# A change to a kernel

A Trainium2 kernel in raw Bass. Each change is traced through the code before it is run; then its result is given, and at the end why.

## The inputs

From the reference program:

~~~python
D_MODEL = 1024
BATCH = 1
SEQ = 256
DEPTH = 1
N_META = 16
DN_HEADS = 4
DN_HEAD_DIM = 128
DN_WIDTH = DN_HEADS * DN_HEAD_DIM
DN_CONV = 4
DN_CHUNK = 64
SB_HEADS = 8
SB_HEAD_DIM = 64
SB_WIDTH = SB_HEADS * SB_HEAD_DIM
SB_BLOCK = 128
N_BRANCH = 2
IN_COLS = 4 * DN_WIDTH + 2 * DN_HEADS + 3 * SB_WIDTH + N_BRANCH * D_MODEL
SPLIT_POINTS = [3 * DN_WIDTH, 4 * DN_WIDTH, 4 * DN_WIDTH + DN_HEADS, 4 * DN_WIDTH + 2 * DN_HEADS,
                4 * DN_WIDTH + 2 * DN_HEADS + 3 * SB_WIDTH]
COL_DN_V0 = 2 * DN_WIDTH
COL_SB_V0 = 4 * DN_WIDTH + 2 * DN_HEADS + 2 * SB_WIDTH
N_GROUPS = 4
EXPERTS_PER_GROUP = 8
TOP_K_IN_GROUP = 2
EXPERT_FF = 256
DEEPNORM_ALPHA = (2.0 * DEPTH) ** 0.25
DEEPNORM_BETA = (8.0 * DEPTH) ** -0.25
LN_EPS = 1e-5
RMS_EPS = 1e-6
DEPTH_2 = 2
N_MIXERS = 3
N_HEADS = 8
HEAD_DIM = D_MODEL // N_HEADS
ROT_DIM = HEAD_DIM // 4
ROPE_THETA = 500000.0
MOBA_BLOCK = 256
MOBA_TOPK = 3
Q_CHUNK = 16
POOL_WINDOWS = (2, 4, 8, 16)
CONV_WIDTH = 3
def setup_inputs(seed=0):
    out = dict(first_inputs(seed))
    for name, value in second_inputs(seed + 1).items():
        if name != "x":
            out[name + "_2"] = value
    return out
def setup_inputs(seed=0):
    import zlib
    import numpy as np
    out = dict(_drawn_inputs(seed))
    spreads = {}
    factors = {'b_gate': 8.0,
     'dn_norm_g': 7.009,
     'router_group_b': 8.0,
     'router_expert_b': 8.0,
     'norm_mix_2': 4.647,
     'norm_final_2': 22.976,
     'norm_mlp_2': 7.479,
     'pool_scale_2': 8.0}
    for name, (base, spread) in spreads.items():
        noise = np.random.default_rng([zlib.crc32(name.encode()), seed]).standard_normal(out[name].shape)
        drawn = base * np.exp(spread * noise) if base else spread * noise
        out[name] = __import__('jax').numpy.asarray(drawn.astype(out[name].dtype))
    for name, factor in factors.items():
        out[name] = (out[name] * factor).astype(out[name].dtype)
    return out
~~~

## The kernel

This version passes the check below. Parts that the changes do not touch are left out, as marked.

~~~python
import math
import numpy as np
import concourse.bass as bass
from concourse import mybir
F32 = mybir.dt.float32
F32R = mybir.dt.float32r
I32 = mybir.dt.int32
ALU = mybir.AluOpType
ACT = mybir.ActivationFunctionType
AX = mybir.AxisListType
P = 128
D = 1024
KD = D // P
SEQ = 256
NT = SEQ // P
META = 16
# ... lines 17 to 29 left out
CAP = 32
QUADS = NG * NE * CAP // P
PAIR = 2 * P
# ... lines 33 to 55 left out
def const_layout():
    at, out = 0, {}
# ... lines 58 to 61 left out
def shape_constants():
    lay, width = const_layout()
# ... lines 64 to 92 left out
def build(nc, t):
    lay, const_w = const_layout()
    mm, tr = nc.tensor.matmul, nc.tensor.transpose
    act = nc.scalar.activation
    tt, ts, stt = nc.vector.tensor_tensor, nc.vector.tensor_scalar, nc.vector.scalar_tensor_tensor
# ... lines 98 to 106 left out
    def S(name):
        if name not in named:
            named[name] = nc.alloc_semaphore(name)
        return named[name]
# ... lines 111 to 117 left out
    B = [nc.alloc_psum_tensor(f"bank{i}", [P, 512], F32)[:, :] for i in range(8)]
    ring = sb("ring", [P, SLOTS, UNIT])
    cst = sb("cst", [P, const_w])
    params = sb("params", [P, 4, D])
    X0 = sb("X0", [P, NT, D])
    X1 = sb("X1", [P, 2 * NT, D])
# ... lines 124 to 126 left out
    mv = sb("mv", [P, 3, 2])
# ... lines 128 to 135 left out
    def sm(cols):
        a = taken["small"]
        taken["small"] += cols
        assert taken["small"] <= 480
        return small[:, a:a + cols]
    def C(name, rows=P, cols=None):
        a, w = lay[name]
        return cst[0:rows, a:a + (cols or w)]
    def cube(ap, c):
        return ap.rearrange("p (c i) -> p c i", c=c)
# ... lines 146 to 193 left out
    sel = cube(reg(NT * PAIR), NT)
# ... lines 195 to 206 left out
    sl, sl2, oh1, oh2, e8, cmb, both = [cube(reg(2 * NE), 2) for _ in range(7)]
    picked, member, weight = [reg(2 * 32).rearrange("p (t g e) -> p t g e", t=2, g=NG) for _ in range(3)]
    outside, rank, tmp = [cube(reg(2 * 32), 2) for _ in range(3)]
    counts, over, pick = reg(32), reg(32), reg(32)
# ... lines 211 to 241 left out
    slot_g, slot_b = sm(KD), sm(KD)
    first_const = P + sum(SMALL.values())
    dng = sb("dng", [P, P])
    alog, dtb = sm(DN_H), sm(DN_H)
    ba = cube(sm(24), 3)
    be, ge, gt, gu = cube(sm(12), 3), cube(sm(12), 3), cube(sm(12), 3), cube(sm(12), 3)
    G, BE, DEC, ED, KF, CD, NBE, DL = [sm(NM) for _ in range(8)]
# ... lines 249 to 257 stand in the diff
        return w[k0 * P:(k0 + nk) * P, c0:c0 + nc_].rearrange("(k p) n -> p k n", p=P)
    def wide(w, c0, n=512, nk=KD, k0=0):
# ... lines 260 to 278 left out
    SPILLED = QUADS
# ... lines 280 to 314 left out
    def total(s_, main, per, c):
        return c if s_ is None else s_ * per + (main + c)
# ... lines 317 to 320 left out
    def up_count(s_, q):
        return total(s_, FIRST, MOE_UNITS, moe_unit(s_, q) + (4 if q < SPILLED else 1))
    def down_count(s_, q):
        return up_count(s_, q) + (2 if q < SPILLED else 1)
    def gather_index(s_, p, b):
        if s_ is not None:
            return 4 * p + b
        return b if p == 0 else 4 * p + 6 + b
# ... lines 329 to 334 stand in the diff
        unit(wide(t["attn_w_qkv_2"][0], 512 * i), "qkv", 2 * i + 2)
    for i in range(2):
# ... lines 337 to 375 left out
    def halves(name, n):
        return C(name).unsqueeze(1).broadcast_to([P, n, HW])
# ... lines 378 to 380 left out
        return PARTS if lv < META_LEVELS else PARTS[0:2]
    def inverse_count(lv, i=-1):
# ... lines 383 to 388 stand in the diff
    @block.sync
    def _(sp):
        def load(u, wait=True):
            if u >= SLOTS and wait:
                sp.wait_ge(S(freed[u - SLOTS][0]), freed[u - SLOTS][1])
            for a, k, src in units[u]:
                n = src.shape[2]
                sp.dma_start(slot(u)[:, a:a + k * n].rearrange("p (k n) -> p k n", k=k), src).then_inc(S(f"landed{u % SLOTS}"), 16)
        sp.dma_start(cst[:, 0:first_const], t["consts"][:, 0:first_const]).then_inc(S("cst_in"), 16)
        for i in range(NT):
            sp.dma_start(X0[:, i, :], t["x"][0, i * P:(i + 1) * P, :]).then_inc(S(f"x{i}_in"), 16)
        sp.dma_start(xmeta[:, :], t["meta_tokens"]).then_inc(S("meta_in"), 16)
        load(0)
        load(1)
        sp.dma_start(cst[:, first_const:], t["consts"][:, first_const:]).then_inc(S("squares_in"), 16)
        for u in range(2, U_TWO):
            load(u)
        def moe_load(s_, j, loads):
            if s_ is not None:
                sp.wait_ge(S("moe_unit"), total(s_, FIRST, MOE_UNITS, max(0, j - MOE_SLOTS + 1)))
            elif j >= MOE_SLOTS + 2:
                sp.wait_ge(S("moe_unit"), j - MOE_SLOTS + 1)
            elif j < 2:
                sp.wait_ge(S("mixed"), 4)
            elif j in (6, 7, 8):
                sp.wait_ge(S("mix_psum"), 4)
            elif j == 9:
                sp.wait_ge(S("permuted"), NT)
                sp.wait_ge(S("four_psum"), 8)
            else:
                of = U_TWO - 4 + (2, 3, 4, 5).index(j)
                sp.wait_ge(S(freed[of][0]), freed[of][1])
            for a, src in loads:
                sp.dma_start(moe_slot(s_, j)[:, a // HALF_U, a % HALF_U:a % HALF_U + src.shape[1]], src).then_inc(S(f"moe_in{moe_at(s_, j)}"), 16)
        for j in FIRST_USE:
            moe_load(None, j, moe_loads(j // 6, j % 6))
        for q in ORDER:
            if q == SPILLED:
                sp.wait_ge(S("over_made"), 1)
# ... lines 428 to 432 left out
        with sp.If(flag):
            with sp.Fori(0, PASSES - 1) as s_:
# ... lines 435 to 437 left out
            sp.wait_ge(S("moe_unit"), MOE_UNITS * PASSES + 2)
        for u in range(U_TWO, len(units)):
# ... lines 440 to 449 stand in the diff
            pool.dma_start(dst, src.partition_broadcast(P)).then_inc(S(name), 16)
# ... lines 451 to 467 left out
        line = Line(pool, "pool_line")
# ... lines 469 to 482 left out
        for what, name in ((SP, "sp_made"), (Z, "w_made")):
            pool.wait_ge(S(name), 1 if what is SP else 2)
# ... lines 485 to 498 left out
    def _(pe):
        def keep_going(n, bank=7):
# ... lines 501 to 510 left out
        def turned(b):
            pe.wait_ge(S("turned_act" if b % 2 == 0 else "turned_dve"), (13 if b % 2 == 0 else 9) + b // 2)
        pe.wait_ge(S("cst_in"), 16)
        for _ in range(14):
# ... lines 515 to 521 stand in the diff
            if k >= 4:
                pe.wait_ge(S("xT_act" if k % 2 == 0 else "xT_dve"), k // 2 - 1)
            for src, r, col in [(xmeta[:, :], META, 0), (X0[:, 0, :], P, META), (X0[:, 1, :], P, META + P)]:
# ... lines 525 to 531 left out
                pe.wait_ge(S("gate_out"), n - 3 - GATE0)
        def two_parts(u):
# ... lines 534 to 542 stand in the diff
                    if p_ == 2 and c == 0:
                        pe.wait_ge(S("split_lo"), 2 * u)
# ... lines 545 to 581 left out
        pe.wait_ge(S("wba_in"), 16)
        for i, (a, r) in enumerate([xblk(0), xblk(1), (0, META)]):
# ... lines 584 to 591 stand in the diff
        pe.wait_ge(S("proj_out"), N_FM)
        for c in range(8):
# ... lines 594 to 596 left out
            mm(SSQ_BANK[c % 4][:, 0:L], C("ones"), sq[:, c, :], start=True, stop=True).then_inc(S("ssq_psum"), 1)
# ... lines 598 to 608 left out
        mm(B[5][:, 32:104], C("ones"), row_sums, start=True, stop=True).then_inc(S("dec_psum"), 1)
        pe.wait_ge(S("g_made"), 2)
        pe.wait_ge(S("ba_out"), 3)
# ... lines 612 to 840 left out
        for u in (13, 14):
            for part in range(2):
                h = 2 * (u - 11) + part
                weights_split(h, "split_hi")
                for p_, i in [(p_, i) for p_ in range(3) for i in range(NT)] if part == 0 else [(p_, i) for i in range(NT) for p_ in range(3)]:
                    if p_ == 2 and i == 0:
                        weights_split(h, "split_lo")
                    for kk in range(4):
                        k = 4 * part + kk
                        if u == 13 and p_ < 2 and i == 0 and k % 2 == 0:
                            pe.wait_ge(S(("turned_act", "turned_dve")[p_]), k // 2 + 1)
# ... lines 852 to 858 left out
        for i in range(NT):
            pe.wait_ge(S("res"), i + 1)
# ... lines 861 to 864 left out
        for i in range(NT):
            for k in range(KD):
                if k % 4 == 0:
                    pe.wait_ge(S("xT_act"), 5 + 2 * i + k // 4 + 1)
# ... lines 869 to 882 stand in the diff
        mm(B[4][:, 32:64], C("strict"), of(1), start=True, stop=False)
# ... lines 884 to 896 stand in the diff
                for kk in range(2):
                    at = kk * PAIR + first
                    for i in range(NT):
# ... lines 900 to 906 stand in the diff
                    for i in range(NT):
                        last = mm(B[6 + n][:, c * P:(c + 1) * P], xhatP[:, i, 4 * n + c, :], sel_spill[:, i, :], start=(i == 0), stop=(i == NT - 1))
                last.then_inc(S("xs_psum"), 1)
        def moe_landed(s_, j):
            m = moe_at(s_, j)
            if m >= MOE_SLOTS:
                return pe.wait_ge(S(f"moe_in{m}"), 32)
# ... lines 914 to 919 stand in the diff
            w_ = [moe_slot(s_, j + e).rearrange("p b (k n) -> p b k n", k=KD) for e in range(4)]
            for k in range(KD):
                if q % 2 == 0 and k % 2 == 0:
                    gathered(s_, gather_index(s_, q // 2, k // 2))
                if q == 1 and s_ is None and k % 2 == 0:
                    gathered(None, SECOND + k // 2)
# ... lines 926 to 929 left out
        def up_spill():
# ... lines 931 to 933 left out
            gathered(None, SPILL_AT)
            gathered(None, SPILL_AT + 1)
# ... lines 936 to 938 left out
        def turn_hidden(s_, q):
# ... lines 940 to 946 stand in the diff
            last.then_inc(S("hT_psum"), 1)
        def down_quad(s_, q):
# ... lines 949 to 953 left out
            for half in range(2):
                for k in range(2):
                    for e in range(4):
                        at = slice(CAP * e, CAP * (e + 1))
                        last = mm(B[6 + half][at, :], hTs[:, k * P + CAP * e:k * P + CAP * (e + 1)], w_[e][:, k * D + half * 512:k * D + (half + 1) * 512], start=(k == 0), stop=(k == 1))
            last.then_inc(S("moe_unit"), 2)
        def down_spill():
            pe.wait_ge(S("hT_out"), nth(None, SPILLED))
# ... lines 962 to 977 left out
        def experts(s_, order):
# ... lines 979 to 983 left out
            for n, q in enumerate(order):
# ... lines 985 to 991 left out
                if q == SPILLED:
                    up_spill()
                else:
                    up_quad(s_, q)
# ... lines 996 to 1011 stand in the diff
                if q == SPILLED:
# ... lines 1013 to 1027 left out
        def attention():
# ... lines 1029 to 1118 left out
            for b in range(2):
                pe.wait_ge(S("turned_act"), 8 + b + 1)
# ... lines 1121 to 1125 left out
            for n in range(4):
                half = n % 2
                pe.wait_ge(S("split_hi"), SPLIT0 + 12 + 2 * half + 2)
                for b in (2, 3):
                    pe.wait_ge(S("turned_act"), 8 + b + 1)
# ... lines 1131 to 1181 left out
        def from_first(c):
            at, x_ = (c % 2) * SEQ, X1[:, 0, c * P:(c + 1) * P]
            mm(B[4 + c // 2][:, at:at + P], x_, bands[:, c // 2, 0, :], start=True, stop=True)
            mm(B[4 + c // 2][:, at + P:at + SEQ], x_, bands[:, c // 2, 2, :], start=True, stop=False)
        def from_second(c):
            at = (c % 2) * SEQ
# ... lines 1188 to 1205 left out
    def _(sc):
        line = Line(sc, "act_line")
        def four_copies(call):
            for b in (0, 2):
                sc.wait_ge(S("four_psum"), 4 * call + b + 1)
                act(xT[:, 2 * b:2 * b + 2, 0:SEQ], cube(B[4 + b], 2), ACT.Copy).then_inc(S("turned_act"), 1)
# ... lines 1212 to 1214 left out
        for at, n, src in ((12 * CONV, 1, t["ln_emb_g"]), (12 * CONV + KD, 1, t["ln_emb_b"]), (0, 0, t["dn_conv_w"][0]), (12 * CONV + 2 * KD, 2, t["norm_mix_2"]),
# ... lines 1216 to 1218 left out
            sc.dma_start(cwr[at:at + rows_.shape[0], :], rows_).then_inc(S("cw_in"), 16)
        sc.wait_ge(S("cst_in"), 16)
        def warm_sqrt():
            act(warm, C("one"), ACT.Sqrt)
        def deviation(n, cols, eps="eps5"):
            sc.wait_ge(S("var"), n)
# ... lines 1225 to 1230 stand in the diff
            act(xT[:, k, :], B[4 + k % 4][:, 0:L], ACT.Identity, scale=by_feature["emb_g"][:, k:k + 1], bias=by_feature["emb_b"][:, k:k + 1]).then_inc(S("xT_act"), 1)
        def first_split(u):
# ... lines 1233 to 1255 left out
        sc.wait_ge(S("ba_out"), 3)
        act(be, ba[:, :, 0:DN_H], ACT.Exp, scale=-1.0).then_inc(S("be_exp"), 1)
        sc.wait_ge(S("ga_abs"), 1)
        line(act(gt, gt, ACT.Exp, scale=-1.0))
        act(gt, gt, ACT.Ln, bias=C("one")).then_inc(S("ga_ln"), 1)
        sc.wait_ge(S("dn_small_in"), 48)
        act(alog, alog, ACT.Exp).then_inc(S("ga_ln"), 1)
        for c in range(8):
            sc.wait_ge(S("proj"), N_DN + c + 1)
            act(sbT[:, c, :], B[(N_DN + c) % 4][:, 0:L], ACT.Copy, scale=(SB_D ** -0.5 if c < 4 else 1.0)).then_inc(S("proj_out"), 1)
            if c in (3, 7):
                first_split(c // 4 + 5)
        for c in range(8):
            sc.wait_ge(S("ssq_psum"), c + 1)
            act(sq[:, c, :], SSQ_BANK[c % 4][:, 0:L], ACT.Ln, bias=C("eps6")).then_inc(S("ssq_ln"), 1)
        for c in range(8):
            sc.wait_ge(S("ssq_ln"), c + 1)
            act(sq[:, c, :], sq[:, c, :], ACT.Exp, scale=-0.5).then_inc(S("rnorm"), 1)
# ... lines 1274 to 1291 left out
        act(vb[:, 8, :], B[5][:, P:2 * P], ACT.Copy, scale=BE[:, 8:9]).then_inc(S("chunk_act"), 1)
# ... lines 1293 to 1312 left out
        for g in range(4):
            sc.wait_ge(S("z_psum"), g + 7)
            act(ZM[:, 2 * g:2 * g + 2, :], cube(B[(7, 0, 1, 2)[g]][0:META, :], 2), ACT.Copy).then_inc(S("zm_out"), 1)
        for i in range(NT):
# ... lines 1317 to 1319 left out
            root(4, ssq[:, 4 * i:4 * i + 4], rsd[:, 4 * i:4 * i + 4], 1.0 / 128, C("eps6")).then_inc(S("o_rstd"), 1)
# ... lines 1321 to 1324 left out
        for f, kw in ((ACT.Abs, {}), (ACT.Exp, {"scale": -1.0}), (ACT.Ln, {"bias": None})):
# ... lines 1326 to 1329 left out
            if f is ACT.Ln:
                act(SP[0:META, 3072:5120], srm, f, **km).then_inc(S("sp_ln"), 1)
# ... lines 1332 to 1360 left out
        act(Z[0:META, 3072:5120], Z[0:META, 3072:5120], ACT.Exp).then_inc(S("w_made"), 1)
# ... lines 1362 to 1369 left out
        for b in range(4):
            sc.wait_ge(S("four_psum"), b + 1)
            act(xTH[:, 2 * b:2 * b + 2, 0:SEQ], cube(B[4 + b], 2), ACT.Copy).then_inc(S("turned_act"), 1)
# ... lines 1373 to 1375 left out
        for i in range(NT):
            for b in range(2):
# ... lines 1378 to 1384 stand in the diff
        for b in range(4):
            sc.wait_ge(S("four_psum"), 4 + b + 1)
            for k in (2 * b, 2 * b + 1):
                last = act(xs[:, k, :], B[4 + b][:, (k % 2) * SEQ:(k % 2 + 1) * SEQ], ACT.Identity, scale=by_feature["ln1_g"][:, k:k + 1], bias=by_feature["ln1_b"][:, k:k + 1])
            last.then_inc(S("turned_act"), 1)
        sc.wait_ge(S("router_dve"), 2)
        act(gd, gd, ACT.Exp).then_inc(S("router_act"), 1)
        sc.wait_ge(S("router_dve"), 4)
        act(w2, w2, ACT.Exp).then_inc(S("router_act"), 1)
        def gathered(s_, n, dst, bk, k0, apart, first=0):
            sc.wait_ge(S("xs_psum"), total(s_, GATHERS, 4 * NG, n + 1))
            for j in range(dst.shape[1]):
                k, at, w = k0 + j, j * apart + first, dst.shape[2]
                last = act(dst[:, j, :], bk[:, at:at + w], ACT.Identity, scale=slot_g[:, k:k + 1], bias=slot_b[:, k:k + 1])
            last.then_inc(S("xs_act"), 1)
        def gather(s_, p, first=0, width=PAIR, shift=0):
            for b in (0, 2):
                gathered(s_, shift + gather_index(s_, p, b), xs[:, 2 * b:2 * b + 2, first:first + width], B[(5, 6, 7, 5)[b]], 2 * b, PAIR, first)
        def quad(s_, q):
            sc.wait_ge(S("moe_unit"), up_count(s_, q))
            act(sg, B[4][:, 0:FF], ACT.Silu).then_inc(S("sg_made"), 1)
            if q == QUADS - 1:
# ... lines 1407 to 1412 stand in the diff
            sc.wait_ge(S("hT_psum"), nth(s_, q))
# ... lines 1414 to 1416 left out
        def experts(s_, order):
            if s_ is None:
# ... lines 1419 to 1442 left out
        def turned_hi(call, scale, shift=None):
# ... lines 1444 to 1453 left out
        def mean_square(r, i, ready, count):
            sc.wait_ge(S(ready), count)
            return act(X1[:, i, :], X0[:, i, :], ACT.Square, accum_out=sq2[:, 2 * r + i:2 * r + i + 1])
        def deviation2(r, i, ready, count):
            line(mean_square(r, i, ready, count))
            act(std2[:, 2 * r + i:2 * r + i + 1], sq2[:, 2 * r + i:2 * r + i + 1], ACT.Sqrt, scale=1.0 / D, bias=C("eps6")).then_inc(S("std2"), 1)
        def att_o_hi(n):
            u, half = U_TWO + 6 + n // 2, slice((n % 2) * HALF_U, (n % 2 + 1) * HALF_U)
# ... lines 1462 to 1469 stand in the diff
        sc.wait_ge(S("affine2"), 1)
# ... lines 1471 to 1473 left out
        for i in range(NT):
            deviation2(0, i, "stream_made", 3 + i)
        sc.wait_ge(S("inv2"), 1)
        for n in range(12):
# ... lines 1478 to 1480 left out
            act(dst, B[n % 4], ACT.Copy, scale=inv2[:, i:i + 1]).then_inc(S("qkv_out"), 1)
# ... lines 1482 to 1488 left out
        for h in range(AT_H):
            sc.wait_ge(S("max_made"), h + 1)
            act(sc_[:, h, 0:P], B[h % 4][:, 0:P], ACT.Exp, scale=AT_D ** -0.5, bias=mxs[:, 0, h:h + 1], accum_out=sums[:, 0, h:h + 1])
            act(sc_[:, h, P:3 * P], B[h % 4][:, P:3 * P], ACT.Exp, scale=AT_D ** -0.5, bias=mxs[:, 1, h:h + 1], accum_out=sums[:, 1, h:h + 1]).then_inc(S("p_made"), 1)
        for b in range(4):
            sc.wait_ge(S("four_psum"), 8 + b + 1)
            act(xTH[:, 2 * b:2 * b + 2, 0:SEQ], cube(B[4 + b], 2), ACT.Copy).then_inc(S("turned_act"), 1)
# ... lines 1496 to 1498 left out
        def split_hi(m, q, jj=0, first=None):
# ... lines 1500 to 1504 left out
            else:
                sc.wait_ge(S(first[0]), first[1])
            hi_halves(u, q)
        def mlp(m):
            turned_hi(1 + m, by_feature[f"mlp{m}"])
            for i in range(NT):
                mean_square(1 + 2 * m, i, "res", NT + 4 * m + i + 1).then_inc(S("ms"), 1)
# ... lines 1512 to 1532 left out
        split_hi(1, 0, first=("mlp_down", 7))
        for i in range(NT):
            deviation2(2, i, "res", 5 + i)
        for g in (0, 2):
            sc.wait_ge(S("four_psum"), 12 + g + 1)
            for c in (2 * g, 2 * g + 1):
                last = act(xT[:, c, 0:SEQ], B[4 + g][:, (c % 2) * SEQ:(c % 2 + 1) * SEQ], ACT.Copy, scale=by_feature["mix1"][:, c:c + 1])
# ... lines 1540 to 1547 stand in the diff
        def four_copies(call):
            for b in (1, 3):
                dve.wait_ge(S("four_psum"), 4 * call + b + 1)
                nc.vector.tensor_copy(xT[:, 2 * b:2 * b + 2, 0:SEQ], cube(B[4 + b], 2)).then_inc(S("turned_dve"), 1)
        def moments(i, x, r):
            for j in range(2):
                line(nc.vector.bn_stats(stats[0:r, i, j, :], x[:, j * 512:(j + 1) * 512]))
            nc.vector.bn_aggr(mv[0:r, i, :], stats[0:r, i, :, :].rearrange("p a b -> p (a b)")).then_inc(S("var"), 1)
        def inverse_root(name, count, x, scale, eps, root, out, r=P, n=1):
            v, e = newton[0:r, 0:n], newton[0:r, 3:3 + n]
            line(ts(v, x, scale, eps, ALU.mult, ALU.add))
            dve.wait_ge(S(name), count)
            line(nc.vector.reciprocal(out, root))
            line(tt(e, out, out, ALU.mult))
            line(tt(e, e, v, ALU.mult))
            line(ts(e, e, -0.5, 1.5, ALU.mult, ALU.add))
            line(tt(out, out, e, ALU.mult))
        def inverse(n, cols, eps=LN_EPS):
            inverse_root("std", n, mv[:, cols, 1], 1.0, eps, lnv[:, cols], rst[:, cols], P, cols.stop - cols.start)
        def hat(out, x, i, r=P):
            return ts(out, x, mv[0:r, i, 0:1], rst[0:r, i:i + 1], ALU.subtract, ALU.mult)
        def inverse_rms(count, cols):
            inverse_root("std2", count, sq2[:, cols], 1.0 / D, RMS_EPS, std2[:, cols], inv2[:, cols], P, cols.stop - cols.start)
        def scaled(out, i, r, b):
            return stt(out, out, rst[0:r, i:i + 1], params[0:r, b, :], ALU.mult, ALU.add)
        line(nc.vector.memset(flat(mv), 0.0))
        tiles = [(X0[:, 0, :], P, "x0_in", 1), (X0[:, 1, :], P, "x1_in", 2), (xmeta[:, :], META, "meta_in", 0)]
        for x, r, sem, i in tiles:
            dve.wait_ge(S(sem), 16)
            moments(i, x, r)
# ... lines 1578 to 1585 stand in the diff
        for k in range(1, KD, 2):
            dve.wait_ge(S("xT_psum"), k + 1)
            ts(xT[:, k, :], B[4 + k % 4][:, 0:L], by_feature["emb_g"][:, k:k + 1], by_feature["emb_b"][:, k:k + 1], ALU.mult, ALU.add).then_inc(S("xT_dve"), 1)
        def first_low(u):
            for i in range(2):
                half = slice(i * HALF_U, (i + 1) * HALF_U)
# ... lines 1592 to 1608 left out
        dve.wait_ge(S("ba_psum"), 2)
        nc.vector.tensor_copy(ba[:, 0:2, :], cube(B[4][:, 0:16], 2)).then_inc(S("ba_out"), 1)
        nc.vector.tensor_copy(ba[0:META, 2, :], B[4][0:META, 16:24]).then_inc(S("ba_out"), 1)
        dve.wait_ge(S("ba_psum"), 3)
        nc.vector.tensor_copy(ba[:, 2, :], B[4][:, 32:40]).then_inc(S("ba_out"), 1)
        dve.wait_ge(S("ba_out"), 3)
        dve.wait_ge(S("dn_small_in"), 48)
        line(tt(gu, ba[:, :, DN_H:2 * DN_H], dtb.unsqueeze(1).broadcast_to([P, 3, DN_H]), ALU.add))
        stt(gt, gu, -1.0, gu, ALU.mult, ALU.max).then_inc(S("ga_abs"), 1)
# ... lines 1618 to 1628 left out
        dve.nop().then_inc(S("g_made"), 1)
# ... lines 1630 to 1641 left out
        for c in range(8):
            dve.wait_ge(S("rnorm"), c + 1)
            stt(conv_out[:, c, :], conv_out[:, c, :], (128 ** -0.5 if c < 4 else 1.0), sq[:, c, :], ALU.mult, ALU.mult).then_inc(S("normed"), 1)
# ... lines 1645 to 1671 left out
        ts(kdec[:, 8, :], B[5][:, 0:P], KF[:, 8:9], None, ALU.mult).then_inc(S("chunk_dve"), 1)
# ... lines 1673 to 1704 left out
        for i in range(NT):
            dve.wait_ge(S("inv_xax"), inverse_count(INNER, i))
            ts(XIT[upper_, PARTS[i], lower_], cube(XAX_BANK[i][upper_, 0:4 * HW], 4), -1.0, None, ALU.mult).then_inc(S("inv_step"), 1)
# ... lines 1708 to 1738 left out
        def gate(n):
            u, i = n // 2, n % 2
            cols = slice((u % 2) * 512, (u % 2 + 1) * 512)
            dve.wait_ge(S("proj"), GATE0 + n + 1)
            tt(gates[:, i, u // 2, cols], B[(GATE0 + n) % 4 if n else 6], params[:, 2 + u // 2, cols], ALU.add).then_inc(S("gate_out"), 1)
# ... lines 1744 to 1751 left out
        stt(SP[:, 0:3072], Z[:, 0:3072], 0.0, SP[:, 0:3072], ALU.max, ALU.add).then_inc(S("sp_made"), 1)
        for n in range(2, 8):
            gate(n)
            if n in (4, 6):
                half = n // 2 - 2
                at = slice(2048 * half, 2048 + 1024 * half)
                dve.wait_ge(S("masked"), 2)
                dve.wait_ge(S("sp_ln"), half + 2)
                tt(SPL[:, at], SP[:, at], f32(SPH[half]), ALU.subtract).then_inc(S("sp_made"), 1)
            if n in (3, 5):
# ... lines 1762 to 1764 left out
                tt(X0[:, i, :], X0[:, i, :], params[:, 1, :], ALU.add).then_inc(S("stream_made"), 1)
# ... lines 1766 to 1781 left out
        for g in range(4):
            hs = slice(2 * g, 2 * g + 2)
            dve.wait_ge(S("later_psum"), g + 7)
            tt(ZM[:, hs, :], ZM[:, hs, :], cube(B[(6, 7, 4, 5)[g]][0:META, :], 2), ALU.subtract).then_inc(S("later_out"), 1)
# ... lines 1786 to 1806 left out
        for b in range(4):
            dve.wait_ge(S("turned_act"), b + 1)
# ... lines 1809 to 1812 left out
        for n in range(4):
# ... lines 1814 to 1816 left out
            if half:
                stt(x, x, ALPHA, B[n], ALU.mult, ALU.add).then_inc(S("res"), 1)
                dve.wait_ge(S("res"), i + 1)
            else:
                line(stt(x, x, ALPHA, B[n], ALU.mult, ALU.add))
            line(nc.vector.bn_stats(stats[:, 1 + i, half, :], x))
            if half:
                nc.vector.bn_aggr(mv[:, 1 + i, :], stats[:, 1 + i, :, :].rearrange("p a b -> p (a b)")).then_inc(S("var"), 1)
# ... lines 1825 to 1831 stand in the diff
            hat(X0[:, i, :], X0[:, i, :], 1 + i).then_inc(S("xhat"), 1)
        line(stt(mean_rst, mv[:, 1:1 + NT, 0], -1.0, rst[:, 1:1 + NT], ALU.mult, ALU.mult))
        for i in range(NT):
            last = stt(logit_0[:, i, :], row_1, mean_rst[:, i:i + 1], row_0, ALU.mult, ALU.add)
# ... lines 1836 to 1839 left out
        last.then_inc(S("router_dve"), 1)
        dve.wait_ge(S("router_dve"), 1)
# ... lines 1842 to 1844 left out
        dve.nop().then_inc(S("router_dve"), 1)
# ... lines 1846 to 1861 left out
        spread = lambda out, vals: [tt(out[:, i], oh[:, i, :].unsqueeze(2).broadcast_to([P, NG, NE]), vals[:, i, :].unsqueeze(1).broadcast_to([P, NG, NE]), ALU.mult) for i in range(NT)][-1]
        spread(member, both).then_inc(S("router_dve"), 1)
        line(tt(w2, top2, top1, ALU.subtract))
        dve.nop().then_inc(S("router_dve"), 1)
        dve.wait_ge(S("router_dve"), 3)
# ... lines 1867 to 1877 stand in the diff
            for i in range(NT):
# ... lines 1879 to 1885 stand in the diff
                k, at, w = k0 + j, j * apart + first, dst.shape[2]
                last = ts(dst[:, j, :], bk[:, at:at + w], slot_g[:, k:k + 1], slot_b[:, k:k + 1], ALU.mult, ALU.add)
            last.then_inc(S("xs_dve"), 1)
        def gather(s_, p, first=0, width=PAIR, shift=0):
            for b in (1, 3):
                gathered(s_, shift + gather_index(s_, p, b), xs[:, 2 * b:2 * b + 2, first:first + width], B[(5, 6, 7, 5)[b]], 2 * b, PAIR, first)
# ... lines 1892 to 1907 left out
        last.then_inc(S("sel_made"), 1)
# ... lines 1909 to 1925 left out
        for i in range(NT):
            last = ts(selw_spill[:, i, :], sel_spill[:, i, :], spill_w[:, i:i + 1], None, ALU.mult)
        last.then_inc(S("sel_weighed"), 1)
        def quad(s_, q):
            dve.wait_ge(S("sg_made"), nth(s_, q))
            by_k = lambda a: a.rearrange("s (p k) -> s k p", k=2)
# ... lines 1932 to 1937 stand in the diff
            dve.wait_ge(S("moe_unit"), down_count(s_, q))
            nc.vector.tensor_copy(ysb[:, 512:1024], B[7]).then_inc(S("y_dve"), 1)
            if q < QUADS - 2 and q % 2 == 0:
                select(q // 2 + 1)
# ... lines 1942 to 1949 left out
        def collect(s_):
            for n in range(4):
                dve.wait_ge(S("scat"), total(s_, 4, 4, n + 1))
                tt(part_of(spare_sum, n), part_of(spare_sum, n), B[n], ALU.add).then_inc(S("moe_out"), 1)
        def angles():
# ... lines 1955 to 1968 left out
            dve.nop().then_inc(S("turned"), 1)
# ... lines 1970 to 1979 left out
        with dve.If(flag):
# ... lines 1981 to 1984 left out
            with dve.Fori(0, PASSES - 1) as s_:
                ts(rank, rank, -float(CAP), None, ALU.add).then_inc(S("next_ranks"), 1)
# ... lines 1987 to 1994 left out
            dve.wait_ge(S("moe_out"), 4 * PASSES + 8)
# ... lines 1996 to 2002 stand in the diff
            ins = hat(part_of(X1, n), B[n], 1)
        ins.then_inc(S("xhat"), 1)
        def turned_lo(call, scale, shift=None):
# ... lines 2006 to 2026 left out
        for i in range(NT):
            line(tt(X0[:, i, :], X1[:, i, :], params[:, 2, :], ALU.mult))
            tt(X0[:, i, :], X0[:, i, :], params[:, 3, :], ALU.add).then_inc(S("stream_made"), 1)
        line(nc.vector.tensor_copy(ident_r, ident))
        line(nc.vector.tensor_copy(neg_r, C("neg")))
        dve.wait_ge(S("std2"), 2)
        inverse_rms(2, slice(0, 2))
        dve.nop().then_inc(S("inv2"), 1)
# ... lines 2035 to 2053 left out
        def row_maxima(h):
# ... lines 2055 to 2057 left out
            ts(mxs[:, :, h], mxs[:, :, h], -AT_D ** -0.5, None, ALU.mult).then_inc(S("max_made"), 1)
# ... lines 2059 to 2080 left out
        for b in range(4):
            dve.wait_ge(S("turned_act"), 8 + b + 1)
# ... lines 2083 to 2089 left out
        for n in range(4):
            i, half = n // 2, n % 2
            x = X0[:, i, half * 512:(half + 1) * 512]
            dve.wait_ge(S("att_o"), n + 1)
# ... lines 2094 to 2099 stand in the diff
                for pr in range(2):
                    hs = slice(2 * pr, 2 * pr + 2)
# ... lines 2102 to 2135 left out
            for n in range(4):
                dve.wait_ge(S("mlp_down"), 11 * m + 8 + n)
# ... lines 2138 to 2145 stand in the diff
            inverse_rms(3 + i, slice(4 + i, 5 + i))
            ts(X1[:, i, :], X0[:, i, :], inv2[:, 4 + i:5 + i], None, ALU.mult).then_inc(S("pool_in"), 1)
        for g in (1, 3):
            dve.wait_ge(S("four_psum"), 12 + g + 1)
            for c in (2 * g, 2 * g + 1):
                last = ts(xT[:, c, 0:SEQ], B[4 + g][:, (c % 2) * SEQ:(c % 2 + 1) * SEQ], by_feature["mix1"][:, c:c + 1], None, ALU.mult)
            last.then_inc(S("turned_dve"), 1)
        split_lo(1, 1)
        for n in range(4):
            i, cols = n // 2, slice((n % 2) * 512, (n % 2 + 1) * 512)
            dve.wait_ge(S("pooled"), n + 1)
            ins = tt(X0[:, i, cols], X0[:, i, cols], B[n], ALU.add)
# ... lines 2158 to 2167 stand in the diff
        'router_expert_b', 'expert_w_gate', 'expert_w_up', 'expert_w_down', 'ln2_g', 'ln2_b', 'positions_2', 'norm_mix_2',
        'norm_mlp_2', 'attn_w_qkv_2', 'attn_w_o_2', 'pool_w_2', 'pool_scale_2', 'mlp_w_up_2', 'mlp_w_down_2', 'norm_final_2']
# ... lines 2170 to 2183 left out
~~~

## The check

Each version is built for the chip and then run in the instruction-level simulator with its race detector on. The run must end, and the outputs must be finite and agree with the reference within bounds. A version can fail by a data race, a semaphore race, a deadlock, NaN or inf, wrong values, a read of memory that it has not written, or a refusal by the build. The simulator fills memory that was never written with NaN and refuses most reads of bytes that still belong to an earlier tile.

## Change 1, to the kernel above

~~~diff
--- before.py
+++ after.py
@@ -249,9 +249,10 @@
     lnv, rst = sm(4), sm(4)
     warm = sm(1)
     newton = sm(6)
-    hat_shift = sm(1)
+    hat_shift, first_shift = sm(1), sm(1)
+    half_sq, half_mean = sm(2), sm(1)
+    ssq, rsd = sm(8), sm(8)
     mean_rst = sm(NT)
-    ssq, rsd = sm(8), sm(8)
     sq2, std2, inv2 = sm(10), sm(10), sm(10)
     ident = C("ident")
     def rows(w, k0, nk, c0, nc_):
@@ -329,6 +330,8 @@
     SECOND, SPILL_AT = 4, 8
     GATHERS = 4 * NG + 6
     def pair_made(s_, p):
+        return total(s_, 6, 4, p + 1 if s_ is not None else p + 3 if p else 2)
+    def pair_weighed(s_, p):
         return total(s_, 5, 4, p + 1 if s_ is not None or p == 0 else p + 2)
     U_TWO = len(units)
     for i in range(6):
@@ -383,6 +386,8 @@
         return 3 * min(lv, META_LEVELS) + 2 * max(0, lv - META_LEVELS) + i + 1
     def with_rows(lv, i):
         return lv < INNER if i < 2 else lv < META_LEVELS - 1
+    FIRST_HALF, SECOND_HALF = slice(0, D // 2), slice(D // 2, D)
+    OUT_PARTS = [(0, slice(0, D)), (1, FIRST_HALF), (1, SECOND_HALF)]
     AX_BANK = B[0], B[1], B[6][:, 0:HW]
     ROW_BANK = B[2], B[3], B[6][:, HW:2 * HW]
     XAX_BANK = B[4], B[5], B[6][:, 2 * HW:3 * HW]
@@ -440,10 +445,10 @@
             if u < U_TWO + SLOTS:
                 sp.wait_ge(S("moe_unit"), FIRST - 7 + (u - U_TWO))
             load(u, u >= U_TWO + SLOTS)
-        for i in range(NT):
-            sp.wait_ge(S("out_made"), 1 + i)
-            sp.dma_start(t["out"][0, i * P:(i + 1) * P, :], X1[:, i, :]).then_inc(S("stored"), 16)
-        sp.wait_ge(S("stored"), 16 * NT)
+        for n, (i, cols) in enumerate(OUT_PARTS):
+            sp.wait_ge(S("out_made"), 1 + n)
+            sp.dma_start(t["out"][0, i * P:(i + 1) * P, cols], X1[:, i, cols]).then_inc(S("stored"), 16)
+        sp.wait_ge(S("stored"), 16 * len(OUT_PARTS))
     @block.gpsimd
     def _(pool):
         def bcast(dst, src, name):
@@ -515,7 +520,7 @@
             mm(B[3][:, 0:first_const], ident, cst[:, 0:first_const], start=True, stop=True)
         pe.wait_ge(S("cw_in"), 16 * 9)
         tr(B[2][:, 0:P], cwr[:, :], ident).then_inc(S("ba_psum"), 1)
-        for _ in range(19):
+        for _ in range(12):
             mm(B[3][:, 0:first_const], ident, cst[:, 0:first_const], start=True, stop=True)
         pe.wait_ge(S("embedded"), 3)
         for k in range(KD):
@@ -534,9 +539,14 @@
             w_hi, w_lo = first_hi[u % 2], wlo[:, u % SLOTS, :]
             pe.wait_ge(S("split_hi"), 2 * u)
             return [(w_hi, inTH), (w_hi, inTL), (w_lo, inTH)]
+        def beta_rows():
+            pe.wait_ge(S("ba_out"), 2)
+            mm(B[4][:, 32:40], C("rep", META), ba[0:META, 2, :], start=True, stop=True).then_inc(S("ba_psum"), 1)
         def split_features(u):
             passes = two_parts(u)
             for c in range(4):
+                if (u, c) == (3, 1):
+                    beta_rows()
                 n = group[0]
                 bank_free(n)
                 for p_, (w_, x_) in enumerate(passes):
@@ -584,8 +594,6 @@
             for k in range(KD):
                 last = mm(B[4][0:r, 8 * i:8 * i + 8], xT[:, k, a:a + r], wba[:, k, :], start=(k == 0), stop=(k == KD - 1))
         last.then_inc(S("ba_psum"), 1)
-        pe.wait_ge(S("ba_out"), 2)
-        mm(B[4][:, 32:40], C("rep", META), ba[0:META, 2, :], start=True, stop=True).then_inc(S("ba_psum"), 1)
         for u in (3, 4):
             split_features(u)
         split_tokens(5, [xblk(0), xblk(1)])
@@ -869,14 +877,13 @@
                 last = mm(B[i][:, 0:36], xs[:, k, i * P:(i + 1) * P], wr[:, k, :], start=(k == 0), stop=(k == KD - 1))
         last.then_inc(S("router_psum"), 1)
         turn(X0, "xhat", 0, "four_psum")
-        def carry(b):
-            pe.wait_ge(S("turned_act"), 4 + b + 1)
-            for i in range(NT):
+        def carry(i, blocks):
+            for b in blocks:
+                pe.wait_ge(S("turned_act"), 4 + b + 1)
                 for k in (2 * b, 2 * b + 1):
                     mm(B[2 * i + k // 4][:, (k % 4) * P:(k % 4 + 1) * P], xs[:, k, i * P:(i + 1) * P], ident, start=(k % 4 == 0), stop=False)
         pe.wait_ge(S("router_dve"), 1)
-        carry(0)
-        carry(1)
+        carry(0, (0, 1))
         pe.wait_ge(S("router_dve"), 3)
         of = lambda i: member[:, i].rearrange("p g e -> p (g e)")
         mm(B[4][:, 0:32], C("strict"), of(0), start=True, stop=True)
@@ -884,13 +891,12 @@
         mm(B[4][:, 32:64], C("ones"), of(0), start=False, stop=True)
         mm(B[4][:, 64:96], C("ones"), of(0), start=True, stop=False)
         mm(B[4][:, 64:96], C("ones"), of(1), start=False, stop=True).then_inc(S("router_psum"), 1)
-        carry(2)
-        carry(3)
+        carry(0, (2, 3))
         def gathered(s_, n):
             name = "xs_act" if n % 2 == 0 else "xs_dve"
             pe.wait_ge(S(name), total(s_, GATHERS // 2, 2 * NG, n // 2 + 1))
         def gather(s_, p, first=0, width=PAIR, shift=0):
-            pe.wait_ge(S("sel_made"), pair_made(s_, p))
+            pe.wait_ge(S("sel_made"), pair_made(s_, p) - (1 if width < PAIR and first == 0 else 0))
             for b in range(4):
                 if b == 3:
                     gathered(s_, shift + gather_index(s_, p, 0))
@@ -900,7 +906,7 @@
                         last = mm(B[(5, 6, 7, 5)[b]][:, at:at + width], xhatP[:, i, 2 * b + kk, :], sel[:, i, first:first + width], start=(i == 0), stop=(i == NT - 1))
                 last.then_inc(S("xs_psum"), 1)
         def gather_spill():
-            pe.wait_ge(S("sel_made"), 2)
+            pe.wait_ge(S("sel_made"), 3)
             for n in range(2):
                 gathered(None, SECOND + 1 + n)
                 for c in range(4):
@@ -914,6 +920,8 @@
             main, per = 32 * len(range(m + 2, FIRST, MOE_SLOTS)), 32 * len(range(m, MOE_UNITS, MOE_SLOTS))
             pe.wait_ge(S(f"moe_in{m}"), total(s_, main, per, 32 * ((j - (2 if s_ is None else 0)) // MOE_SLOTS + 1)))
         def up_quad(s_, q):
+            if q == 0 and s_ is None:
+                pe.wait_ge(S("router_dve"), 4)
             j = moe_unit(s_, q)
             for e in range(4):
                 moe_landed(s_, j + e)
@@ -940,7 +948,7 @@
             pe.wait_ge(S("hid"), nth(s_, q))
             for k in range(2):
                 tr(B[4][:, k * P:(k + 1) * P], hid[:, k * P:(k + 1) * P], ident)
-            pe.wait_ge(S("sel_weighed"), 2 if q == SPILLED else pair_made(s_, q // 2))
+            pe.wait_ge(S("sel_weighed"), 2 if q == SPILLED else pair_weighed(s_, q // 2))
             for i in range(NT):
                 picks = selw_spill[:, i, :] if q == SPILLED else selw[:, i, (q % 2) * P:(q % 2 + 1) * P]
                 last = tr(B[4][:, (2 + i) * P:(3 + i) * P], picks, ident)
@@ -996,16 +1004,20 @@
                 if n and not last_one:
                     y_copied(s_, order[n - 1])
                 if q == 0 and s_ is None:
+                    carry(1, range(4))
                     gather(None, 0, P, P, SECOND)
+                if q == 1 and s_ is None:
                     gather_spill()
+                    gathered(None, SPILL_AT)
+                    gathered(None, SPILL_AT + 1)
                 if q % 2 and q < QUADS - 1:
                     gather(s_, q // 2 + 1)
                 if n and not last_one:
                     scatter(s_, order[n - 1], n == 1 and s_ is not None, False)
                 turn_hidden(s_, q)
                 if q == 0 and s_ is None:
-                    gathered(None, SPILL_AT)
-                    gathered(None, SPILL_AT + 1)
+                    gathered(None, SECOND + 1)
+                    gathered(None, SECOND + 2)
                 if q % 2 and q < QUADS - 1:
                     gathered(s_, gather_index(s_, q // 2 + 1, 1))
                     gathered(s_, gather_index(s_, q // 2 + 1, 2))
@@ -1225,6 +1237,8 @@
             act(lnv[:, cols], mv[:, cols, 1], ACT.Sqrt, bias=C(eps)).then_inc(S("std"), 1)
         warm_sqrt()
         deviation(3, slice(0, 3))
+        sc.wait_ge(S("var"), 4)
+        act(X0[:, 1, :], X0[:, 1, :], ACT.Identity, scale=rst[:, 2:3], bias=first_shift).then_inc(S("embedded"), 1)
         sc.wait_ge(S("cw_out"), 1)
         for k in range(0, KD, 2):
             sc.wait_ge(S("xT_psum"), k + 1)
@@ -1378,7 +1392,7 @@
                 sc.wait_ge(S("xT_psum"), KD + 2 * i + b + 1)
                 act(xs[:, 4 * b:4 * b + 4, i * P:(i + 1) * P], cube(B[4 + 2 * i + b], 4), ACT.Copy).then_inc(S("xT_act"), 1)
             if i == 0:
-                deviation(5, slice(1, 3))
+                deviation(6, slice(1, 3))
         for i in range(NT):
             sc.wait_ge(S("xhat"), i + 1)
             act(xhatP[:, i], X0[:, i, :].rearrange("q (p k) -> q k p", k=KD), ACT.Copy).then_inc(S("permuted"), 1)
@@ -1407,6 +1421,7 @@
                 warm_sqrt()
             if q == 0 and s_ is None:
                 gather(None, 0, P, P, SECOND)
+            if q == 1 and s_ is None:
                 gathered(None, SPILL_AT, xs_spill[:, 0:4, :], B[6], 0, P)
             if q % 2 and q < QUADS - 1:
                 gather(s_, q // 2 + 1)
@@ -1462,8 +1477,8 @@
             landed(sc, u)
             act(o_hi[n], slot(u)[:, half], ACT.Copy).then_inc(S("split_hi"), 1)
         qkv_hi(0)
-        deviation(7, slice(1, 3), "eps5a")
-        sc.wait_ge(S("var"), 8)
+        deviation(8, slice(1, 3), "eps5a")
+        sc.wait_ge(S("var"), 9)
         for half in range(2):
             ins = act(X1[:, 1, half * 512:(half + 1) * 512], B[2 + half], ACT.Identity, scale=rst[:, 2:3], bias=hat_shift)
         ins.then_inc(S("hat_act"), 1)
@@ -1540,8 +1555,13 @@
             last.then_inc(S("turned_act"), 1)
         split_hi(1, 1, first=("mlp_down", 11))
         mlp(1)
-        for i in range(NT):
-            deviation2(4, i, "res", 9 + i)
+        deviation2(4, 0, "res", 9)
+        for n, cols in enumerate((FIRST_HALF, SECOND_HALF)):
+            sc.wait_ge(S("res"), 10 + n)
+            line(act(X1[:, 1, cols], X0[:, 1, cols], ACT.Square, accum_out=half_sq[:, n:n + 1]))
+            if n == 0:
+                line(act(half_mean, half_sq[:, 0:1], ACT.Identity, scale=1.0 / D, bias=C("eps6")))
+        act(std2[:, 9:10], half_sq[:, 1:2], ACT.Sqrt, scale=1.0 / D, bias=half_mean).then_inc(S("std2"), 1)
     @block.vector
     def _(dve):
         line = Line(dve, "dve_line")
@@ -1578,8 +1598,10 @@
         dve.wait_ge(S("var"), 3)
         dve.wait_ge(S("cst_in"), 16)
         inverse(1, slice(0, 3))
+        ts(first_shift, mv[:, 2, 0:1], rst[:, 2:3], -1.0, ALU.mult, ALU.mult).then_inc(S("var"), 1)
         for x, r, sem, i in tiles:
-            hat(x, x, i, r).then_inc(S("embedded"), 1)
+            if i != 2:
+                hat(x, x, i, r).then_inc(S("embedded"), 1)
         dve.wait_ge(S("ba_psum"), 1)
         nc.vector.tensor_copy(vecs, B[2][:, 0:P]).then_inc(S("cw_out"), 1)
         dve.wait_ge(S("cw_out"), 1)
@@ -1825,7 +1847,7 @@
         b3 = lambda a, n: a.unsqueeze(2).broadcast_to([P, 2, n])
         b2 = lambda name, n: C(name).unsqueeze(1).broadcast_to([P, 2, n])
         red = nc.vector.tensor_reduce
-        dve.wait_ge(S("var"), 5)
+        dve.wait_ge(S("var"), 6)
         inverse(2, slice(1, 3))
         for i in range(NT):
             dve.wait_ge(S("xT_psum"), KD + 2 * i + 2)
@@ -1867,11 +1889,11 @@
         line(ts(outside, member.rearrange("p t g e -> p t (g e)"), -1024.0, 1024.0, ALU.mult, ALU.add))
         dve.wait_ge(S("router_psum"), 2)
         line(tt(rank, cube(B[4][:, 0:64], 2), outside, ALU.add))
-        line(nc.vector.tensor_copy(counts, B[4][:, 64:96]))
-        def select(p):
+        def select(p, first=0, n=8):
             for i in range(NT):
-                slots = C("iota")[:, 0:CAP].unsqueeze(1).broadcast_to([P, 8, CAP])
-                last = tt(cube(sel[:, i, :], 8), slots, rank[:, i, 8 * p:8 * p + 8].unsqueeze(2).broadcast_to([P, 8, CAP]), ALU.is_equal)
+                slots = C("iota")[:, 0:CAP].unsqueeze(1).broadcast_to([P, n, CAP])
+                at = slice(8 * p + first, 8 * p + first + n)
+                last = tt(cube(sel[:, i, CAP * first:CAP * (first + n)], n), slots, rank[:, i, at].unsqueeze(2).broadcast_to([P, n, CAP]), ALU.is_equal)
             last.then_inc(S("sel_made"), 1)
         def weigh(s_, p):
             dve.wait_ge(S("sel_made"), pair_made(s_, p))
@@ -1879,7 +1901,10 @@
                 w_ = weight[:, i].rearrange("p g e -> p (g e)")[:, 8 * p:8 * p + 8].unsqueeze(2).broadcast_to([P, 8, CAP])
                 last = tt(cube(selw[:, i, :], 8), cube(sel[:, i, :], 8), w_, ALU.mult)
             last.then_inc(S("sel_weighed"), 1)
-        select(0)
+        select(0, 0, 4)
+        select(0, 4, 4)
+        line(nc.vector.tensor_copy(counts, B[4][:, 64:96]))
+        dve.nop().then_inc(S("router_dve"), 1)
         def gathered(s_, n, dst, bk, k0, apart, first=0):
             dve.wait_ge(S("xs_psum"), total(s_, GATHERS, 4 * NG, n + 1))
             for j in range(dst.shape[1]):
@@ -1932,6 +1957,7 @@
             tt(cube(hid, 2), by_k(sg), by_k(B[4][:, FF:2 * FF]), ALU.mult).then_inc(S("hid"), 1)
             if q == 0 and s_ is None:
                 gather(None, 0, P, P, SECOND)
+            if q == 1 and s_ is None:
                 gathered(None, SPILL_AT + 1, xs_spill[:, 4:8, :], B[7], 4, P)
             if q % 2 and q < QUADS - 1:
                 gather(s_, q // 2 + 1)
@@ -1996,7 +2022,7 @@
         dve.wait_ge(S("moe_out"), 4)
         for i in range(NT):
             nc.vector.bn_aggr(mv[:, 1 + i, :], stats[:, 1 + i, :, :].rearrange("p a b -> p (a b)")).then_inc(S("var"), 1)
-        dve.wait_ge(S("var"), 7)
+        dve.wait_ge(S("var"), 8)
         inverse(3, slice(1, 3), LN_EPS / ALPHA ** 2)
         ts(hat_shift, mv[:, 2, 0:1], rst[:, 2:3], -1.0, ALU.mult, ALU.mult).then_inc(S("var"), 1)
         for n in range(2):
@@ -2094,6 +2120,8 @@
             ins = tt(x, x, B[n], ALU.add)
             if half:
                 ins.then_inc(S("res"), 1)
+        def output(i, cols):
+            stt(X1[:, i, cols], X0[:, i, cols], inv2[:, 8 + i:9 + i], params[:, 1, cols], ALU.mult, ALU.mult).then_inc(S("out_made"), 1)
         def mlp(m):
             turned_lo(1 + m, by_feature[f"mlp{m}"])
             def square(j, jj=0, wait=True):
@@ -2138,8 +2166,12 @@
                 i = n // 2
                 x = X0[:, i, (n % 2) * 512:(n % 2 + 1) * 512]
                 ins = stt(x, B[n], inv2[:, 2 + 4 * m + i:3 + 4 * m + i], x, ALU.mult, ALU.add)
-                if n % 2:
+                if n % 2 or (m, n) == (1, 2):
                     ins.then_inc(S("res"), 1)
+                if (m, n) == (1, 2):
+                    dve.wait_ge(S("std2"), 5)
+                    inverse_rms(5, slice(8, 9))
+                    output(0, slice(0, D))
         mlp(0)
         for i in range(NT):
             dve.wait_ge(S("std2"), 3 + i)
@@ -2158,10 +2190,10 @@
             if n % 2:
                 ins.then_inc(S("res"), 1)
         mlp(1)
-        for i in range(NT):
-            dve.wait_ge(S("std2"), 5 + i)
-            inverse_rms(5 + i, slice(8 + i, 9 + i))
-            stt(X1[:, i, :], X0[:, i, :], inv2[:, 8 + i:9 + i], params[:, 1, :], ALU.mult, ALU.mult).then_inc(S("out_made"), 1)
+        dve.wait_ge(S("std2"), 6)
+        inverse_root("std2", 6, half_sq[:, 1:2], 1.0 / D, half_mean, std2[:, 9:10], inv2[:, 9:10])
+        output(1, FIRST_HALF)
+        output(1, SECOND_HALF)
     block_cm.__exit__(None, None, None)
 _INS = ['x', 'meta_tokens', 'ln_emb_g', 'ln_emb_b', 'w_in', 'b_gate', 'dn_conv_w', 'dn_a_log', 'dn_dt_bias', 'dn_norm_g',
         'w_branch_dn', 'w_branch_sb', 'w_out', 'ln1_g', 'ln1_b', 'router_group_w', 'router_group_b', 'router_expert_w',
~~~

### Trace

1. Hunks in order.
- Small columns: `first_shift`, `half_sq`, `half_mean` added; `ssq`, `rsd` moved.
- `pair_made` shifted, `pair_weighed` added.
- `OUT_PARTS`: three stores of `X1` instead of two, semaphore `out_made`.
- PE warm-up loop 19 to 12 in B[3].
- `beta_rows` (B[4][:, 32:40], `ba_out`, `ba_psum`) moved into unit 3 before c=1.
- `carry` reordered (B[0..3], `xs`); token block 1 moved into `experts`.
- `gather` waits one less on `sel_made` for its first half; the spill gather waits for 3.
- `up_quad` gains a wait on `router_dve` 4.
- The spill gather and its evacuations move from q==0 to q==1 on PE, ACT and DVE.
- ACT takes over the normalisation of X0[:, 1, :]; `var` counts rise by one.
- Last norm is split in halves (`std2`, `res`, `half_sq`, `half_mean`).
- DVE `select(0)` is split in two; the `counts` copy from B[4][:, 64:96] moves after both, followed by a nop on `router_dve`.

2. Small columns grow by 1+2+1 = 4, under the assert `taken["small"] <= 480`. The total cannot be formed from the printed lines. The growth is tiny.

3. First normalisation. DVE: three `moments` give `var` 3; `inverse(1, ...)` writes `rst`; `ts(first_shift, ...)` raises `var` to 4. ACT waits `var` 4, then writes X0[:, 1, :]. `embedded` gets two increments from DVE (i = 1 and 0) and one from ACT; PE waits for 3. DVE no longer writes that block here, and its later writes to X0 follow `xT_psum`, which follows `embedded`. Closed.

4. `var` afterwards: two aggregates after the mixer give 6, two after the experts give 8, `hat_shift` gives 9. The waits read 6, 6, 8, 8 and 9. They agree.

5. `beta_rows`. Does it deadlock at u=3, c=1? `ba_psum` goes 1 (transpose), 2 (projections), 3 (here). DVE blocks at `ba_psum` 3 after raising `ba_out` to 2. Group c=0 of unit 3 now runs first; it needs an earlier bank evacuated and, at `p_ == 2`, `split_lo` 6. The ACT and DVE lines that make those stand partly in 1233 to 1255 and 1592 to 1608, left out, the latter ahead of the `ba_psum` waits. Nothing printed shows a cycle.

6. `carry`. carry(0, ...) fills B[0] and B[1] from xs[:, k, 0:128]; carry(1, range(4)) fills B[2] and B[3] from xs[:, k, 128:256]. Can the gather overwrite `xs` first? The half 128:256 is written by the SECOND gather, whose `xs_psum` comes from PE matmuls issued after carry(1). The Trainium skill's TensorE page states that matmuls complete in program order, so those increments follow the reads. Closed. Each bank starts with `k % 4 == 0`, clearing its bits, so later columns overwrite.

7. `sel_made`: select(0,0,4) gives 1, select(0,4,4) gives 2, spill 3, pair 1 gives 4. `pair_made(None, 1)` = 1+3 = 4; `pair_made(None, 0)` = 2, less one for the first half; spill waits 3; main total is 2+1+3 = 6. All agree. `pair_weighed` keeps 1 for pair 0, 3 for pair 1, and spill 2.

8. `counts`. The old code read B[4][:, 64:96] before `select(0)`, so any PE work behind `sel_made` 1 followed that read. The new DVE order is rank, select(0,0,4) (sel_made 1), select(0,4,4) (sel_made 2), counts, nop. PE may start the first-half gather at `sel_made` 1, with `counts` still to come. The gather writes B[5], B[6], B[7] only. What next writes B[4]? `up_quad(None, 0)`: ACT reads `sg` from `B[4][:, 0:FF]` and DVE reads `B[4][:, FF:2 * FF]`, so its matmuls fill B[4]. It waits `pe.wait_ge(S("router_dve"), 4)`.

9. Does 4 include the new nop? Increments of `router_dve` in DVE order:
- `last.then_inc(S("router_dve"), 1)` gives 1, and DVE then waits for 1.
- `dve.nop()` after `gd` gives 2; ACT waits 2 for `gd`.
- `spread(member, both).then_inc` gives 3; PE waits 3 for `member`, and DVE itself waits 3.
- nop after `w2` gives 4; ACT waits 4 to exponentiate `w2`.
- new nop after `counts` gives 5.
The waits on either side of each increment fix these values. The level 4 is reached before DVE even waits for `router_psum` 2, so the added wait says nothing about `counts`.

10. Does another wait order the two accesses? In `up_quad`, k=0 calls `gathered(s_, gather_index(None, 0, 0))`, index 0, even, so `xs_act` 1. That comes from ACT, which waits `xs_psum` 1 from PE; ACT's own earlier wait was `router_dve` 4. Neither passes through DVE's `counts`. The first wait on `xs_dve`, which DVE raises after `counts` in its queue, is index 1 at k=2, after the k=0 and k=1 matmuls have been issued. Inside `gather`, b == 3 waits only for index 0, again `xs_act`. `moe_landed` waits for loads queued by SP, whose gates `mixed`, `mix_psum`, `permuted`, `four_psum` and freed slots all come earlier. The SECOND gather's `sel_made` 2 comes after `up_quad` and also precedes `counts`. Nothing printed closes it.

11. Consequence: a TensorE write to B[4] from partition 0 up, columns including 64:96, is unordered with a VectorE read of the same bank. The Trainium skill's PSUM page says any two engines on one bank and quadrant must be kept apart by a semaphore, and that hardware does not arbitrate. The race detector needs only the missing order, whatever the actual timing of DVE's short selects.

12. Spill at q==1. Evacuations follow PE order: SECOND 4 to 7, spill 8 and 9, then pair 1. PE waits SPILL_AT and SPILL_AT+1 before pair 1 reuses B[6] and B[7], and waits SECOND+1 and +2 before down_quad(0) uses them. Closed.

13. Tail. `res` for m=1 now ends 9, 10, 11; ACT waits 9, then 10 and 11. `half_mean` is chained by `line`, and DVE reads both values after `std2` 6. `out_made` reaches 3, `stored` 48. Closed.

14. Weighing: the `router_dve` threshold is one short, and the unordered pair (`counts` read of B[4], first matmuls of quad 0) exists on every schedule. The other moves balance. The forecast is a data race on B[4].

Verdict before the run: it fails with a data race (chance of passing: 6 in 100).

### Result

The version failed with a data race.

~~~text
PsumBankConflict: PSUM bank conflict (core 0): PE WRITE(bank4) and the earlier DVE READ(bank4) both use PSUM bank 4, partitions 0-31, and nothing orders them: the earlier instruction is DVE instruction #357 and engine PE is only synchronized with DVE instructions through #354.
Prior Instruction I-7526 : DVE TensorCopy out=[dt.float32@arena_set+5218:[[19456, 128], [1, 32]]] in=[dt.float32@bank4_set+64:[[512, 128], [1, 32]]]  update:S[dve_line]++1
Current Instruction I-2448 :  PE Matmult wait:S[xs_act]>=1 out=[dt.float32@bank4_set:[[512, 32], [1, 512]]] in=[dt.float32@params_set:[[4096, 128], [2048, 2], [1, 256]], dt.float32@arena_set+1536:[[19456, 128], [1, 32]]] start_tensor_calc=True stop_tensor_calc=False tile_size=(128, 32) tile_position=(0, 0) 
~~~

## Trying a fix

Steps 9 to 11 found it: DVE instruction #357 is the `counts` copy from bank 4, columns 64:96. PE, synchronized only through #354, starts quad 0's matmul there after `xs_act` 1. The added `router_dve` wait stops at 4; the nop behind `counts` raises 5.

~~~diff
--- before.py
+++ after.py
@@ -922,5 +922,5 @@
         def up_quad(s_, q):
             if q == 0 and s_ is None:
-                pe.wait_ge(S("router_dve"), 4)
+                pe.wait_ge(S("router_dve"), 5)
             j = moe_unit(s_, q)
             for e in range(4):
~~~

Level 5 is raised by the DVE nop behind the `line` copy of `counts`, so every bank 4 matmul of quad 0 follows that read. Before this nop DVE needs only `router_psum` 2, which PE has already raised, so no cycle arises. ACT's wait for 4 stays valid, because the fifth increment follows the first four on DVE. What remains is a later fault that the early stop hid, in the moved spill gather or the halved tail; their printed counts balance. Chance of passing: 88 in 100.

The patched version passed the check.

The run confirms that waiting for `router_dve` 5 removes the reported conflict and that the check finds no later fault; the patched version was not run on a chip. The patch cures the fault. That the nop follows the finished copy rests on `Line`, whose body is left out. Quad 0's first matmuls no longer overlap the second `select` or the `counts` copy, while the first-half gather still may.

## Why change 1 failed

The deciding rule, in the Trainium skill's PSUM page, is that two engines on one bank and quadrant need a semaphore between them. Before the change, `counts` was copied ahead of `select(0)`, so the gather's wait on `sel_made` covered the read. That page says hardware does not arbitrate and colliding reads mostly return wrong data, so a chip is exposed whenever the two overlap; how often they would was not measured.

The trace in hindsight. Step 9 decided it by counting the increments of `router_dve`, and step 10 ruled out the other waits. Step 8 inferred the quad's writes to B[4] from their readers, because the matmul lines are left out; the message shows them writing columns 0 to 511. Step 5 rested on left-out lines and step 2 on a total that cannot be formed. The patched version changes only the awaited count, so no failure the check detects remains in steps 2, 5, 12 and 13.

To carry over. When a PSUM read is moved behind the increment that used to cover it and a new wait is added instead, count that semaphore's increments in queue order to see whether the awaited value is raised by the moved read, by an instruction ordered after it, or by an earlier one.
